# A change to a kernel

A Trainium2 kernel in Tile. Each change is traced through the code before it is run; then its result is given, and at the end why.

## The inputs

From the reference program:

~~~python
D_MODEL = 1024
BATCH = 1
SEQ = 512
DEPTH = 1
DEC_BATCH = 8
DEC_SEQ = 8
PAST_LEN = 4096
PAGE_SIZE = 128
N_HEADS = 8
HEAD_DIM = 64
N_KV = 2
HPG = N_HEADS // N_KV
D_ATT = N_HEADS * HEAD_DIM
KV_W = N_KV * HEAD_DIM
CMP_BLOCK = 32
CMP_STRIDE = 16
CMP_HIDDEN = 128
SLC_BLOCK = 64
N_SEL = 16
WINDOW = 512
Q_CHUNK = 32
S5_GROUP = 16
S5_STATE = 64
D_SSM = 512
N_SSM_GROUPS = D_SSM // S5_GROUP
N_BUCKETS = 32
MAX_DISTANCE = 128
ALPHA = (2 * DEPTH) ** 0.25
BETA = (8 * DEPTH) ** -0.25
LN_EPS = 1e-5
IN_WIDTHS = (D_ATT, KV_W, KV_W, KV_W, KV_W, KV_W, KV_W, 3 * N_HEADS, D_ATT, D_SSM, D_SSM, 2 * D_MODEL)
D_IN = sum(IN_WIDTHS)
kernel_name = 'nsa_s5_parallel_deepnorm_step'
~~~

The reference program's inputs, by name, type and shape:

~~~text
x_prompt: float32 [1, 512, 1024]
x_sample: float32 [8, 8, 1024]
cache_kv_cmp: float32 [1, 320, 128, 2, 2, 64]
cache_kv_slc: float32 [1, 320, 128, 2, 2, 64]
state_win_kv: float32 [1, 8, 512, 2, 2, 64]
state_ssm_re: float32 [1, 8, 32, 64]
state_ssm_im: float32 [1, 8, 32, 64]
page_table: int32 [8, 32]
rel_bias: float32 [32, 8]
w_in: float32 [1, 1024, 4888]
cmp_w1: float32 [1, 2, 32, 64, 128]
cmp_b1: float32 [1, 2, 128]
cmp_w2: float32 [1, 2, 128, 64]
cmp_b2: float32 [1, 2, 64]
cmp_pos: float32 [1, 2, 32, 64]
ssm_a_re: float32 [1, 32, 64]
ssm_a_im: float32 [1, 32, 64]
ssm_log_dt: float32 [1, 32]
ssm_b_re: float32 [1, 32, 64, 16]
ssm_b_im: float32 [1, 32, 64, 16]
ssm_c_re: float32 [1, 32, 16, 64]
ssm_c_im: float32 [1, 32, 16, 64]
ssm_d: float32 [1, 32, 16]
ssm_glu_w: float32 [1, 2, 512, 512]
ssm_glu_b: float32 [1, 2, 512]
w_att_out: float32 [1, 512, 1024]
w_ssm_out: float32 [1, 512, 1024]
w_o: float32 [1, 1024, 1024]
ln_g: float32 [1, 1024]
ln_b: float32 [1, 1024]
~~~

## The kernel

This version passes the check below. Parts that the changes do not touch are left out, as marked.

~~~python
import math
from contextlib import ExitStack
import numpy as np
import concourse.bass as bass
import concourse.tile as tile
from concourse import mybir
F = mybir.dt.float32
FR = mybir.dt.float32r
I32 = mybir.dt.int32
AF = mybir.ActivationFunctionType
OP = mybir.AluOpType
AX = mybir.AxisListType
PSUM = bass.MemoryType.PSUM
DRAM = bass.MemoryType.DRAM
DM = 1024
SEQ = 512
NB = 8
NT = 8
TOK = SEQ + NB * NT
NH = 8
HD = 64
ALPHA = 2.0 ** 0.25
NEG = -1e30
LZ = 640
NCB = 255
ZST = 3
EARLY = 2
OFF_Q, OFF_KV, OFF_ZA, OFF_U, OFF_ZS, OFF_GM = 0, 512, 1304, 1816, 2328, 2840
def _buckets(dist):
    n = np.maximum(dist, 0)
    nf = np.maximum(n, 1).astype(np.float32)
    large = 16 + (np.log(nf / np.float32(16)) / np.float32(math.log(8.0)) * np.float32(16)).astype(np.int32)
    return np.where(n < 16, n, np.minimum(large, 31))
# ... lines 34 to 38 left out
    def put(where, name, a):
        a = np.asarray(a, np.float32).reshape(a.shape[0], -1)
        full = np.zeros((128, a.shape[1]), np.float32)
        full[:a.shape[0]] = a
        start = sum(c.shape[1] for c in where)
        where.append(full)
        at[name] = (start, start + a.shape[1])
# ... lines 46 to 70 left out
def rr(ap, pat, **kw):
    return ap.rearrange(pat, **kw)
class Hybrid:
    def __init__(self, ctx, tc, A, O, stop=None, dbg=None):
        self.ctx, self.tc, self.nc, self.A, self.O = ctx, tc, tc.nc, A, O
        self.dbg = dbg or {}
        self.stop = stop
    def pool(self, name, bufs=1, side=None, space=None, ctx=None):
        kw = {}
        if space is not None:
            kw["space"] = space
        else:
            kw["side"] = side
        if space is not DRAM:
            kw["reuse_waits"] = "tile"
        return (ctx or self.ctx).enter_context(self.tc.tile_pool(name=name, bufs=bufs, **kw))
    def act(self, out, in_, func=AF.Copy, **kw):
        return self.nc.scalar.activation(out, in_, func, **kw)
    def after(self, ins, *others):
        for o in others:
            self.tc.add_manual_dep(ins.ins, o.ins.name, mybir.DependencyInfo(mybir.DependencyClass.Sync, mybir.DependencyReason.DATA))
    def split(self, hi, lo, src, scale=None, lo_eng=None):
        nc = self.nc
        eng = lo_eng or nc.vector
        if scale is None:
            self.act(hi, src)
            eng.tensor_tensor(lo, src, hi.bitcast(F), op=OP.subtract)
        else:
            self.act(hi, src, scale=scale)
            eng.scalar_tensor_tensor(lo, src, scale, hi.bitcast(F), op0=OP.mult, op1=OP.subtract)
    def mm3(self, out, lh, rh, start, stop, **kw):
        (lhi, llo), (rhi, rlo) = lh, rh
        mm = self.nc.tensor.matmul
        mm(out, lhi, rhi, start=start, stop=False, **kw)
        mm(out, lhi, rlo, start=False, stop=False, **kw)
        mm(out, llo, rhi, start=False, stop=stop, **kw)
    def tr(self, out, in_):
        k = in_.shape[0]
        return self.nc.tensor.transpose(out, in_, self.ident[:k, :k])
    def psum(self, tag, shape, name=None):
        return self.ps.tile(shape, F, name=name or ("p_" + tag), tag=tag, bufs=self.psbufs[tag])
    def bank(self):
        self.turn += 1
        return self.psum(self.banks[self.turn % len(self.banks)], [128, 512])
    def tap(self, name, ap):
        if name in self.dbg:
            self.nc.sync.dma_start(self.dbg[name], ap)
# ... lines 118 to 160 left out
    def constants(self):
        nc, A, cp = self.nc, self.A, self.cp
        self.c1 = cp.tile([128, _CST.shape[1]], F, name="cst")
        nc.sync.dma_start(self.c1[:], A["cst"])
        def c(name, k=128):
            a, b = _AT[name]
            return self.c1[:k, a:b]
        self.ident, self.ob, self.hm, self.cmod, self.i16 = c("ident"), c("ob"), c("hm"), c("cmod"), c("i16")
        self.c4 = c("c4")
    def tables(self):
        nc, A, cp = self.nc, self.A, self.cp
        tp = self.p0
        c2 = tp.tile([128, _CST2.shape[1]], F, name="cst2")
        nc.sync.dma_start(c2[:], A["cst2"])
        def c(name, k=128):
            a, b = _AT[name]
            return c2[:k, a:b]
        rel = tp.tile([33, 8], F, name="relx")
        nc.sync.dma_start(rel[0:32, :], A["rel_bias"])
        nc.vector.memset(rel[32:33, :], 1.0)
        v = tp.tile([8, LZ], F, name="vtab")
# ... lines 182 to 185 left out
        self.vD = self.dr.tile([8, LZ], F, name="vD")
        nc.gpsimd.dma_start(self.vD[:], v[:])
        vd = self.vD[:]
        btr = tp.tile([128, 136], F, name="btr")
# ... lines 190 to 192 left out
        bts = cp.tile([128, 136], F, name="bts")
# ... lines 194 to 196 left out
        self.bc = cp.tile([128, NCB], F, name="bc")
        nc.vector.tensor_copy(self.bc[:, 0:247], self.rel31.to_broadcast([128, 247]))
        nc.vector.tensor_copy(self.bc[:, 247:255], rr(bts[:, 0:128], "p (n s) -> p n s", s=16)[:, :, 15])
        self.bw = cp.tile([128, 4, 128], F, name="bw")
# ... lines 201 to 203 left out
        self.bl = cp.tile([128, 16, 8], F, name="bl")
        nc.vector.tensor_copy(self.bl[:], rr(bts[:, 0:128], "p (c s) -> p s c", s=16))
        self.bn = cp.tile([128, 4, 64], F, name="bn")
# ... lines 207 to 211 left out
        pt = tp.tile([32, 8], I32, name="pt")
        with nc.allow_non_contiguous_dma("page table"):
            nc.sync.dma_start(pt[:], rr(A["page_table"], "b p -> p b"))
        ptf = tp.tile([32, 8], F, name="ptf")
# ... lines 216 to 219 left out
        fi = tp.tile([128, 2, 8], F, name="fi")
        nc.vector.tensor_scalar(fi[:], pi[:], 8.0, self.cmod, op0=OP.mult, op1=OP.add)
        self.idx = cp.tile([128, 2, 8], I32, name="idx")
        nc.vector.tensor_copy(self.idx[:], fi[:])
        self.idx2 = cp.tile([128, 2, 2, 8], I32, name="idx2")
        for h in range(2):
            nc.vector.tensor_scalar(self.idx2[:, h], fi[:], 2.0, float(h), op0=OP.mult, op1=OP.add)
        px = tp.tile([32, 8, 8], F, name="ptx")
# ... lines 228 to 231 left out
        self.idx4 = cp.tile([128, 8, 8], I32, name="idx4")
# ... lines 233 to 235 left out
    def load_x(self):
        nc, A, pa = self.nc, self.A, self.pa
        self.xTh = pa.tile([128, 8, TOK], FR, name="xTh")
        self.xTl = pa.tile([128, 8, TOK], FR, name="xTl")
        self.xTs = pa.tile([128, 8, 64], F, name="xTs")
        z = self.p0.tile([128, 128], F, name="zero")
        nc.vector.memset(z[:], 0.0)
        pz = self.psum("ca", [128, 128])
        def warm(n, *behind):
            for _ in range(n):
                mm = nc.tensor.matmul(pz[:], z[:], z[:], start=True, stop=True)
                self.after(mm, *behind)
        warm(10)
        for i in range(5):
            m = 128 if i < 4 else 64
            src = rr(A["x_prompt"], "o (i p) c -> (o i) p c", p=128)[i] if i < 4 else rr(A["x_sample"], "b t c -> (b t) c")
            x = self.p0.tile([128, DM], F, name="xp", tag="xp", bufs=5)
# ... lines 253 to 268 left out
    def w_raw(self, pieces, cut=1):
        w = self.pc.tile([128, 8, 264], F, name="wraw", tag="raw", bufs=2)
        at = 0
        for c, m in pieces:
            for k in range(cut):
                ks = slice(8 // cut * k, 8 // cut * (k + 1))
                self.wdma = self.nc.sync.dma_start(w[:, ks, at:at + m], rr(self.A["w_in"], "(k p) c -> p k c", p=128)[:, ks, c:c + m])
            at += m
        return w
    def w_split(self, w, n, paired=False, cut=1, eng=None):
        self.wn += 1
        hi, lo = ((self.pa, self.pc)[self.wn % 2].tile([128, 8, 264], FR, name=nm, tag=nm, bufs=1) for nm in ("whi", "wlo"))
# ... lines 281 to 309 left out
    def inproj_u(self):
        nc, pa = self.nc, self.pa
        self.uD = self.dr.tile([TOK, 512], F, name="uD")
        for j in range(2):
            raw = self.wu if j == 0 else self.w_raw([(OFF_U + 256, 256)])
            hi, lo = self.w_split(raw, 256, cut=2 - j)
            def put(i, p):
                n = 256 if i < 4 else 128
                st = pa.tile([128, TOK], F, name="ust", tag="zst", bufs=ZST)
                self.act(st[:, 0:n], p[:, :n])
                dst = self.uD[i * 128:min(i * 128 + 128, TOK), j * 256:(j + 1) * 256]
                nc.gpsimd.dma_start(dst if i < 4 else rr(dst, "t (h c) -> h t c", h=2), st[:, 0:n])
            self.natural(raw, hi, lo, 256, put)
    def inproj_kv(self):
        nc, A, O, cp, pa = self.nc, self.A, self.O, self.cp, self.pa
        kvc = [pa.tile([128, TOK], F, name="kvc", tag="zst", bufs=ZST) for _ in range(2)]
        self.kvn = self.pk.tile([128, 4, 536], F, name="kvn")
        self.kvs = cp.tile([64, 792], F, name="kvs")
        self.kvD = self.dr.tile([SEQ, 256], F, name="kvD")
# ... lines 329 to 331 left out
            def put(i, p):
                if i == 4:
                    for h in range(2):
                        self.act(self.kvs[:, 264 * j + 132 * h:264 * j + 132 * (h + 1)], p[h * 64:(h + 1) * 64, :132])
                elif j:
                    self.act(self.kvn[:, i, 264 * j - 256:264 * j + 8], p[:, :264])
                else:
                    self.act(kvc[i // 2][:, i % 2 * 256:i % 2 * 256 + 256], p[:, :256])
                    self.act(self.kvn[:, i, 0:8], p[:, 256:264])
# ... lines 341 to 345 left out
        self.gp = cp.tile([128, 4, 24], F, name="gp")
        self.gs = cp.tile([64, 24], F, name="gs")
# ... lines 348 to 350 left out
    def kv_out(self):
        nc, A, O = self.nc, self.A, self.O
        for a in range(2):
            nc.scalar.dma_start(rr(O[3 + a], "d o (i p) k g e -> p (d o i) (k g e)", p=128), self.kvn[:, :, a * 256:(a + 1) * 256])
            nc.scalar.dma_start(rr(O[7 + a], "d b t k g e -> (d b t) (k g e)"), self.kvs[:, a * 256:(a + 1) * 256])
        win = rr(O[9], "d b w k g e -> (d b) w (k g e)")
        for b in range(NB):
            nc.scalar.dma_start(win[b, 504:512, :], self.kvs[b * 8:(b + 1) * 8, 512:768])
    def proj(self, hi, lo, u, put):
        for hf in range(2):
            p = self.bank()
            s = slice(hf * 288, hf * 288 + 288)
            c = slice(u * 128, (u + 1) * 128)
            for k in range(8):
                self.mm3(p[:, :288], (hi[:, k, c], lo[:, k, c]), (self.xTh[:, k, s], self.xTl[:, k, s]), k == 0, k == 7)
            put(s, p[:, :288])
    def inproj_q(self):
        nc, cp, pa = self.nc, self.cp, self.pa
        self.qs = self.pk.tile([128, 2, 4, SEQ], FR, name="qs")
        self.grp = [slice(g * 64, (g + 1) * 64) for g in range(2)]
        self.qb = cp.tile([128, 4, 128], F, name="qb")
# ... lines 372 to 376 left out
                def put(s, p):
                    n = min(s.stop, SEQ) - s.start
                    t = slice(s.start, s.start + n)
                    for g in range(2):
                        a, b = self.grp[g], self.grp[1 - g]
                        self.act(self.qs[a, g, r, t], p[a, :n], scale=0.125)
                        nc.vector.scalar_tensor_tensor(self.qs[b, g, r, t], p[a, :n], 0.125, self.qs[a, g, r, t].bitcast(F),
                                                       op0=OP.mult, op1=OP.subtract)
                        if s.stop > SEQ:
                            c0 = g * 32 + r * 8
                            self.act(rr(self.qb[a], "p w (b c) -> p w b c", b=2)[:, :, :, c0:c0 + 8],
                                     rr(p[a, n:], "p (w b t) -> p w b t", w=4, b=2), scale=0.125)
                self.proj(hi, lo, u, put)
    def inproj_rest(self, first, last):
        nc, pa = self.nc, self.pa
        if not first:
            self.zD = self.dr.tile([8, 128, TOK], F, name="zD")
            self.gD = self.dr.tile([16, 128, TOK], F, name="gD")
        win = rr(self.O[9], "d b w k g e -> (d b) (w k g e)")
        old = rr(self.A["state_win_kv"], "b w k g e -> b (w k g e)")
        for j2 in range(first, last):
# ... lines 398 to 406 left out
            for u in range(2):
                j = 2 * j2 + u
                st = pa.tile([128, TOK], F, name="zst", tag="zst", bufs=ZST)
                def put(s, p):
                    self.act(st[:, s], p, AF.Tanh, scale=0.5)
                    if j < 8:
                        nc.vector.scalar_tensor_tensor(st[:, s], st[:, s], 1.0, p, op0=OP.add, op1=OP.mult)
                self.proj(hi, lo, u, put)
                (nc.sync if j < 8 else nc.gpsimd).dma_start(self.zD[j] if j < 8 else self.gD[j - 8], st[:])
    def s5(self):
        nc, A, O, p5 = self.nc, self.A, self.O, self.p5
        V, G = nc.vector, nc.gpsimd
        TT, TS, ST = V.tensor_tensor, V.tensor_scalar, V.scalar_tensor_tensor
        def t5(shape, name, tag=None, bufs=1):
            return p5.tile(shape, F, name=name, tag=tag or name, bufs=bufs)
# ... lines 422 to 444 left out
        self.kD = self.dr.tile([32, 16, 240], F, name="kD")
# ... lines 446 to 453 left out
        mg, ph, k, x, x2, sv, cv, t0, t1, t2 = (t[:] for t in w)
        magic = 1.5 * 2.0 ** 23
        ki_ = p5.tile([128, 32], I32, name="ki_")
# ... lines 457 to 486 left out
        TT(sv, sv, x, op=OP.mult)
        TT(sv, sv, x, op=OP.add)
# ... lines 489 to 498 left out
        TT(x, sv, sq, op=OP.mult)
# ... lines 500 to 502 left out
        TT(sv, sv, cq, op=OP.mult)
        TT(sv, sv, t2, op=OP.add)
# ... lines 505 to 527 left out
        def cmul(o, a, b, n):
            so, sa = slice(8 - o - n + 1, 9 - o), slice(8 - a - n + 1, 9 - a)
            br = pr[:, 8 - b:9 - b, :].to_broadcast([128, n, 32])
            bi = pi[:, 8 - b:9 - b, :].to_broadcast([128, n, 32])
            TT(tt[:, :n, :], pi[:, sa, :], bi, op=OP.mult)
            TT(pr[:, so, :], pr[:, sa, :], br, op=OP.mult)
            TT(pr[:, so, :], pr[:, so, :], tt[:, :n, :], op=OP.subtract)
            TT(tt[:, :n, :], pi[:, sa, :], br, op=OP.mult)
            TT(pi[:, so, :], pr[:, sa, :], bi, op=OP.mult)
            TT(pi[:, so, :], pi[:, so, :], tt[:, :n, :], op=OP.add)
# ... lines 538 to 540 left out
        def bc(t):
            return rr(t, "p (g o) -> p g o", o=1).to_broadcast([128, 32, 16])
# ... lines 543 to 559 left out
        def powers(dst, x, y, g0, m0, mn, step=1):
            tmp = t5([128, 8, 9, 16], "wb", "wb")
            def f(t):
                return rr(t[:, g0:g0 + 8, :], "p g (o c) -> p g o c", o=1).to_broadcast([128, 8, mn, 16])
            def q(t):
                v = t[:]
                return bass.AP(tensor=v.tensor, offset=v.offset + m0 * 32 + g0, ap=[v.ap[0], [1, 8], [32 * step, mn], [0, 16]])
            TT(tmp[:, :, :mn, :], f(y), q(pi), op=OP.mult)
            TT(dst, f(x), q(pr), op=OP.mult)
            TT(dst, dst, tmp[:, :, :mn, :], op=OP.add)
        U = t5([128, 32, 96], "U")
        X = t5([128, 73, 2, 16], "X")
# ... lines 572 to 607 left out
        self.yD = self.dr.tile([32, 128, 72], F, name="yD")
        kd = self.kD[:]
        def kern(b):
# ... lines 611 to 624 left out
            T = t5([128, 8, 128], "T", "wa", 2)
# ... lines 626 to 628 left out
            return ca, T
        def read(b, ca, T):
            g0 = b * 8
            Hg = t5([128, 8, 72], "Hg", "Hg", 1)
# ... lines 633 to 678 left out
        def swap(t):
            return bass.AP(tensor=t.tensor, offset=t.offset + 16, ap=list(t.ap)[:-2] + [[-16, 2], [1, 16]])
        def turn(dst, src, k, t, n):
            m = [rr(ak[:, j, k], "p (o r) g -> p o r g", o=1).to_broadcast([128, n, 2, 16]) for j in range(2)]
            G.tensor_tensor(t[:, 0, :n], m[0], src, op=OP.mult)
            G.tensor_tensor(t[:, 1, :n], m[1], swap(src), op=OP.mult)
            G.tensor_tensor(dst, dst, t[:, 0, :n], op=OP.add)
            G.tensor_tensor(dst, dst, t[:, 1, :n], op=OP.add)
# ... lines 687 to 702 left out
        hs = t5([128, 8, 2, 16], "hs")
        p = self.psum("S", [128, 2, 128])
        for j in range(2):
            self.tr(p[:, j, :], sn[:, j, :])
        V.tensor_copy(rr(hs[:], "p b r g -> p r b g"), rr(p[:], "p r (b g) -> p r b g", b=8))
        Z, Z2 = t5([128, 2, 8, 16], "Z", "s1", 2), t5([128, 2, 8, 16], "Z2", "s1", 2)
        for ri in range(2):
            m = [rr(ak[:, j, 0, ri], "p (o g) -> p o g", o=1).to_broadcast([128, 8, 16]) for j in range(2)]
            TT(Z[:, ri], hs[:, :, ri], m[0], op=OP.mult)
            TT(Z2[:, ri], hs[:, :, 1 - ri], m[1], op=OP.mult)
        TT(Z[:], Z[:], Z2[:], op=OP.add)
        TT(Z[:], Z[:], rr(X[:, 64:72], "p b r g -> p r b g"), op=OP.add)
# ... lines 715 to 721 left out
        for b in range(4):
            read(b, *kt[b])
            if b < 2:
                kt.append(kern(b + 2))
        pf = self.psum("S", [16, 2, 128])
        for ri in range(2):
# ... lines 728 to 732 left out
    def silu2(self, kv, h, n, pool, bufs=1):
        nc = self.nc
        hs = pool.tile([128, 2, n], F, name="hs", tag="hs", bufs=bufs)
        th = pool.tile([128, 2, n], F, name="hth", tag="hth", bufs=1)
        self.act(hs[:], h, AF.Identity, bias=self.hb[:, kv:kv + 1])
        self.act(th[:], hs[:], AF.Tanh, scale=0.5)
        nc.vector.scalar_tensor_tensor(hs[:], th[:], 1.0, hs[:], op0=OP.add, op1=OP.mult)
        return hs
    def cmp_weights(self):
        nc, A, cp = self.nc, self.A, self.cp
        self.hb = cp.tile([128, 2], F, name="hb")
        self.w2 = cp.tile([128, 2, 64], F, name="w2")
        self.kb2 = cp.tile([128, 1], F, name="kb2")
        self.vb2 = cp.tile([128, 128], F, name="vb2")
        self.b1 = cp.tile([128, 2], F, name="b1c")
        self.pos = cp.tile([128, 2, 2, 8], F, name="pos")
        nc.sync.dma_start(self.w2[:], rr(A["cmp_w2"], "k h d -> h k d"))
        for g in range(2):
            nc.sync.dma_start(self.kb2[g * 64:(g + 1) * 64], rr(A["cmp_b2"][0:1], "o d -> d o"))
            b2 = A["cmp_b2"]
            nc.sync.dma_start(self.vb2[:, g * 64:(g + 1) * 64],
                              bass.AP(tensor=b2.tensor, offset=b2.offset + 64, ap=[[0, 128], [1, 64]]))
        with nc.allow_non_contiguous_dma("small vectors"):
            nc.sync.dma_start(self.b1[:], rr(A["cmp_b1"], "k h -> h k"))
        for kv in range(2):
            pn, pt = (self.p5.tile([128, 8, 32], F, name=nm, tag="s1", bufs=2) for nm in ("pn", "pt"))
# ... lines 759 to 764 left out
    def load_w1(self, dst, kv, f):
        src = rr(self.A["cmp_w1"][kv], "(f a p) (e d) h -> f a d (p e) h", f=2, a=4, e=2)
        for a in range(4):
            self.nc.sync.dma_start(dst[a * 32:(a + 1) * 32], src[f, a])
    def blocks(self, out, in_):
        self.nc.vector.transpose(out=out, in_=in_)
    def prompt(self):
        nc, A, cp, pp = self.nc, self.A, self.cp, self.pp
        V = nc.vector
        self.banks = "mm", "mm", "ca"
        bt = pp.tile([128, 8, 512], F, name="bt")
        vd = self.vD[:]
        nc.gpsimd.dma_start(bt[:], bass.AP(tensor=vd.tensor, offset=vd.offset + 1, ap=[[1, 128], [LZ, 8], [1, 512]]))
        KT = pp.tile([128, 2, 2, 512], FR, name="kth"), pp.tile([128, 2, 2, 512], FR, name="ktl")
# ... lines 779 to 786 left out
        for kv in range(2):
            ch = pp.tile([128, 4, 2, 64], F, name="ch", tag="pt", bufs=4)
# ... lines 789 to 791 left out
            xt = pp.tile([128, 8, 66], F, name="xt", tag="xt", bufs=2)
            for g in range(2):
                self.blocks(xt[:, :, g * 32:(g + 1) * 32], ch[:, :, g])
            V.tensor_copy(xt[:, :, 64:66], rr(self.pos[:, kv], "p f r -> p r f"))
            xts.append(xt)
        kczs = pp.tile([128, 2, 2, 32], FR, name="kczs")
        vcp = pp.tile([32, 128], F, name="vcp")
        nc.gpsimd.memset(vcp[:], 0.0)
        self.aD = self.dr.tile([128, 4, SEQ], F, name="aD")
        def first(kv):
            w = pp.tile([128, 16, 128], F, name="w1", tag="b8", bufs=3)
            for f in range(2):
                self.load_w1(w[:, 8 * f:8 * f + 8], kv, f)
            return w
# ... lines 806 to 814 left out
    def prompt_compress(self, kv, w1, xt, kczs, vcp):
        nc, pp = self.nc, self.pp
        V = nc.vector
# ... lines 818 to 822 left out
        ph = rr(ph[:, 0:64], "p (g n) -> p g n", g=2)[:, :, 0:31]
        sl = self.silu2(kv, ph, 31, pp)
        p2 = self.psum("S", [128, 128])
        if kv:
            for g in range(2):
                nc.tensor.matmul(p2[0:31, g * 64:(g + 1) * 64], sl[:, g, :], self.w2[:, 1, :], start=True, stop=True)
            V.scalar_tensor_tensor(vcp[0:31, :], p2[0:31, :], 0.5, self.vb2[0:31, :], op0=OP.mult, op1=OP.add)
            return
        kcz = pp.tile([128, 32], F, name="kcz", tag="bcp")
        nc.gpsimd.memset(kcz[:], 0.0)
        nc.gpsimd.memset(kczs[:, :, 1].bitcast(F), 0.0)
        for g in range(2):
            nc.tensor.matmul(p2[g * 64:(g + 1) * 64, 0:31], self.w2[:, 0, :], sl[:, g, :], start=True, stop=True)
        self.act(kcz[:, 0:31], p2[:, 0:31], AF.Identity, bias=self.kb2[:], scale=0.5)
        for g in range(2):
            a, b = self.grp[g], self.grp[1 - g]
# ... lines 839 to 841 left out
    def split_keys(self, hi, lo, src):
        for g in range(2):
            a, b = self.grp[g], self.grp[1 - g]
            self.act(hi[a, g], src[a])
            self.act(hi[b, g], src[a])
            self.nc.vector.tensor_tensor(lo[a, g], src[a], hi[a, g].bitcast(F), op=OP.subtract)
    def prompt_scores(self, out, g, r, q, hi, lo):
        mm, t = self.nc.tensor.matmul, slice(q, q + 128)
        mm(out, self.qs[:, g, r, t], hi, start=True, stop=False)
        mm(out, self.qs[:, g, r, t], lo, start=False, stop=True)
    def prompt_tile(self, i, KT, kczs, vcp, bt):
        nc, pp = self.nc, self.pp
        V = nc.vector
        def small(name, n=8):
            return pp.tile([128, n], F, name=name, tag=name, bufs=2)
# ... lines 857 to 861 left out
        for br in range(2):
            P4s = []
            for g in range(2):
                P4 = pp.tile([128, 4, 512], F, name="P4", tag="b8", bufs=3)
                P4s.append(P4)
                mx, sm = (small(nm)[:, 0:4] for nm in ("amx", "asm"))
                for r in range(4):
                    p = self.psum("S", [128, 512])
                    self.prompt_scores(p[:, :n], g, r, q0, KT[0][:, br, g, :n], KT[1][:, br, g, :n])
                    back = bass.AP(tensor=bv.tensor, offset=bv.offset + 512 * (g * 4 + r) + n - 1, ap=[bv.ap[0], [-1, n]])
                    V.tensor_tensor_reduce(out=P4[:, r, :n], in0=p[:, :n], in1=back, scale=1.0,
                                           scalar=NEG, op0=OP.add, op1=OP.max, accum_out=mx[:, r:r + 1])
                V.tensor_scalar(mx[:], mx[:], -1.0, None, op0=OP.mult)
                for r in range(4):
                    self.act(P4[:, r, :n], P4[:, r, :n], AF.Exp, bias=mx[:, r:r + 1], accum_out=sm[:, r:r + 1])
                V.reciprocal(sm[:], sm[:])
                V.tensor_tensor(sm[:], sm[:], rr(self.gp[:, i], "p (h k) -> p h k", k=3)[:, g * 4:g * 4 + 4, 1 + br], op=OP.mult)
                for r in range(4):
                    if r < 1:
                        self.act(P4[:, r, :n], P4[:, r, :n], scale=sm[:, r:r + 1])
                    else:
                        V.tensor_scalar(P4[:, r, :n], P4[:, r, :n], sm[:, r:r + 1], None, op0=OP.mult)
            for kt in range(i + 1):
                PTs = []
                for g in range(2):
# ... lines 887 to 889 left out
                    PT = pp.tile([128, 512], F, name="pt", tag="pt", bufs=4)
                    done = self.act(PT[:], pt[:])
                    PTs.append(PT)
                c0 = 256 * br + 128
                for g in range(2):
                    mm = nc.tensor.matmul(acc[gr[g]], self.kvn[:, kt, c0 + g * 64:c0 + (g + 1) * 64], PTs[g][:], start=br == 0 and kt == 0,
                                          stop=False, skip_group_check=True)
                    if g == 0:
                        self.after(mm, done)
            yield
        nb = min(31, 7 + 8 * i)
        bcp = pp.tile([128, 4, 2, 32], F, name="bcp", tag="bcp")
# ... lines 902 to 905 left out
        for r in range(4):
            for g in range(2):
                nc.tensor.matmul(p[:, r, g], self.qs[:, g, r, q0:q0 + 128], rr(kczs[:, g], "p k n -> p (k n)"), start=True, stop=True)
        pc = pp.tile([128, 8, 32], F, name="pc", tag="pc", bufs=1)
        pv = rr(p[:], "p r g n -> p (r g) n")
        V.tensor_tensor(pc[:], pv[:, :, 32:64], rr(bcp[:], "p r g n -> p (r g) n"), op=OP.add)
        V.tensor_tensor(pc[:], pc[:], pv[:, :, 0:32], op=OP.add)
        mx, sm = small("amx"), small("asm")
        V.tensor_reduce(mx[:], pc[:], axis=AX.X, op=OP.max)
        V.tensor_scalar(mx[:], mx[:], -1e28, None, op0=OP.max)
        def b32(t):
            return rr(t, "p (h o) -> p h o", o=1).to_broadcast([128, 8, 32])
# ... lines 918 to 927 left out
        for g in range(2):
# ... lines 929 to 931 left out
            pcTs.append(pp.tile([32, 512], F, name="pcT", tag="pt", bufs=4))
            done = self.act(pcTs[g][:], rr(pt[:], "n r q -> n (r q)"))
        for g in range(2):
            mm = nc.tensor.matmul(acc[gr[g]], vcp[:, gr[g]], pcTs[g][:], start=False, stop=True, skip_group_check=True)
            if g == 0:
                self.after(mm, done)
        st = pp.tile([128, 4, 128], F, name="ast", tag="ast", bufs=1)
# ... lines 939 to 941 left out
    def gather(self, out, cache, idx):
        src = rr(self.A[cache], "n (k s) v g d -> (n k) (s v g d)", s=out.shape[1])
        self.nc.gpsimd.indirect_dma_start(
            out=rr(out, "c s v g d -> c (s v g d)"), out_offset=None, in_=src,
            in_offset=bass.IndirectOffsetOnAxis(ap=idx, axis=0))
    def compress_setup(self):
        nc, A, pw = self.nc, self.A, self.pw
        self.w1s = [[pw.tile([128, 16, 128], FR, name=f"w1{nm}{kv}") for nm in ("h", "l")] for kv in range(2)]
        for kv, (hi, lo) in enumerate(self.w1s):
            raw = pw.tile([128, 16, 128], F, name="w1r", tag="xt", bufs=2)
# ... lines 952 to 956 left out
        for i in range(2):
            e = [pw.tile([128, 2, 2, 130], FR, name=f"ev{nm}{i}") for nm in ("h", "l")]
            for t in e:
                nc.gpsimd.memset(t[:].bitcast(F), 0.0)
            self.evs.append(e)
        for _ in self.compress_half(1, NB):
            pass
    def compress_gather(self, u):
        b, q = divmod(u, 4)
        G = self.pc.tile([128, 2, 4, 2, 2, 64], F, name="gc", tag="raw", bufs=2)
        for t in range(2):
            self.gather(G[:, t], "cache_kv_cmp", self.idx4[:, 2 * q + t, b:b + 1])
        return G
    def compress_rows(self, h):
        return [(self.pw if h else self.pc).tile([128, 8, 2, 128], F, name="xt", tag="xt" if h else nm, bufs=h + 1) for nm in ("whi", "wlo")]
    def compress_blocks(self, xs, u, G):
        for t in range(2):
            at = (2 * (u % 2) + t) * 32
            for kv in range(2):
                for g in range(2):
                    self.blocks(xs[kv][:, :, g, at:at + 32], G[:, t, :, kv, g])
                    yield
    def compress_half(self, j, ahead):
        xs = self.compress_rows(j % 2)
        self.xs.append(xs)
        for u in (2 * j, 2 * j + 1):
            yield from self.compress_blocks(xs, u, self.G.pop(0))
            if u + 2 < 4 * ahead:
                self.G.append(self.compress_gather(u + 2))
    def first_layer(self, kv, h, x, acc):
        for k2 in range(4):
            self.evn += 1
            xt = self.evs[self.evn % 2]
            self.split(xt[0][:, :, :, 1:129], xt[1][:, :, :, 1:129], x[:, 2 * k2:2 * k2 + 2])
            for r in range(2):
                for f in range(2):
                    wj = 8 * f + 2 * k2 + r
                    to, at, n = (126, 0, 130) if h and f else (128 * h, 1 + f, 128)
                    self.mm3(acc[:, :, to:to + n], (self.w1s[kv][0][:, wj, :], self.w1s[kv][1][:, wj, :]),
                             (xt[0][:, r, :, at:at + n], xt[1][:, r, :, at:at + n]),
                             h == 0 and wj == 0, h == 1 and wj == 15, skip_group_check=True)
            yield
    def second_layer(self, kv, sl, p2, out):
        nc, V = self.nc, self.nc.vector
        p2 = p2[:, kv]
        if kv == 0:
            for g in range(2):
                nc.tensor.matmul(rr(p2[g * 64:(g + 1) * 64], "p t d -> p (t d)")[:, 0:255], self.w2[:, 0, :], sl[:, g, :],
                                 start=True, stop=True)
            V.memset(out[:, 255:256], 0.0)
            self.act(out[:, 0:255], rr(p2, "p t d -> p (t d)")[:, 0:255], AF.Identity, bias=self.kb2[:], scale=0.5)
        else:
            for t in range(2):
                m = 128 - t
                for g in range(2):
                    nc.tensor.matmul(p2[:m, t, g * 64:(g + 1) * 64], sl[:, g, t * 128:t * 128 + m], self.w2[:, 1, :],
                                     start=True, stop=True)
                V.scalar_tensor_tensor(out[:m, t], p2[:m, t], 0.5, self.vb2[:m, :], op0=OP.mult, op1=OP.add)
    def compress(self, store):
        late = None
        for j in range(2 * NB):
            b, h = divmod(j, 2)
            w = b // 2
            rows = self.compress_half(j + 1, NB) if 0 < j < 2 * NB - 1 else iter(())
            if not h:
                accs = [self.psum("mm", [128, 2, 256]) for _ in range(2)]
            xs = self.xs.pop(0)
            for kv in range(2):
                for k, _ in enumerate(self.first_layer(kv, h, xs[kv], accs[kv])):
                    for _ in range(3 if kv + k == 0 else 2):
                        next(rows, None)
                    if k == 1 and late:
                        self.second_layer(*late)
                        late = None
                    if k == 3 and h:
                        if w not in store:
                            store[w] = [self.pb.tile([128, 2] + [256] * (1 - v) + [2, 128] * v, F, name=nm, tag=nm, bufs=1)
                                        for v, nm in enumerate(("kc", "vc"))]
                        sl = self.silu2(kv, accs[kv][:, :, 0:255], 255, self.pw, 2)
                        if not kv:
                            p2 = self.psum("ca", [128, 2, 2, 128])
                        late = kv, sl, p2, store[w][1][:, :, b % 2] if kv else store[w][0][:, b % 2]
                    yield
            for _ in rows:
                pass
        self.second_layer(*late)
    def attend_setup(self):
        nc, A, cp, pb = self.nc, self.A, self.cp, self.pb
        p = self.psum("tr", [128, 2, 64])
        for br in range(2):
            self.tr(p[:, br, :], self.kvs[:, 256 * (br + 1):256 * (br + 1) + 128])
        self.kn = pb.tile([128, 2, 64], F, name="kn")
        self.act(self.kn[:], p[:])
        selt = pb.tile([64, 4, 128], F, name="selt", tag="P", bufs=3)
        a, b = _AT["selt"]
        self.selt_dma = nc.sync.dma_start(rr(selt[:], "p q r -> p (q r)"), A["cst2"][0:64, a:b])
        p = self.psum("S", [128, 4, 24])
        for w in range(4):
            nc.tensor.matmul(p[:, w, :], selt[:, w, :], self.gs[:], start=True, stop=True)
        t = pb.tile([128, 4, 3, 8], F, name="gtmp", tag="pcs", bufs=1)
        self.gr = pb.tile([128, 4, 3], F, name="gr")
        for w in range(4):
            nc.vector.tensor_tensor(t[:, w], rr(p[:, w, :], "p (h k) -> p k h", k=3),
                                    rr(self.hm, "p (o h) -> p o h", o=1).to_broadcast([128, 3, 8]), op=OP.mult)
        nc.vector.tensor_reduce(rr(self.gr[:], "p w k -> p (w k)"), rr(t[:], "p w k h -> p (w k) h"), axis=AX.X, op=OP.add)
        self.ats = cp.tile([128, 4, 64], F, name="ats")
    def col(self, name, n=1):
        return self.pb.tile([128, n], F, name=name, tag=name, bufs=2)
    def pair_mm(self, out, keys, w, done=None):
        for b in range(2):
            r = slice(b * 64, (b + 1) * 64)
            mm = self.nc.tensor.matmul(out[r], self.qb[:, w, r], keys[b], start=True, stop=True)
            if b == 0 and done is not None:
                self.after(mm, done)
    def pv(self, acc, PT, vals, start, stop):
        for b in range(2):
            for g in range(2):
                r = slice(b * 64 + g * 32, b * 64 + g * 32 + 32)
                self.nc.tensor.matmul(acc[r], PT[:, r], vals(b)[:, g * 64:(g + 1) * 64], start=start, stop=stop, skip_group_check=True)
    def branch(self, w, keys, vals, groups, add, new, name, left=None):
        nc, pb = self.nc, self.pb
        V = nc.vector
        P = [pb.tile([128, 8, 128], F, name="P", tag="P", bufs=3) for _ in range((groups + 1) // 2)]
        def tiles(gi):
            return P[gi // 2][:, gi % 2 * 4:gi % 2 * 4 + 4]
        nadd = sum(len(add(gi)) for gi in range(groups)) + (new is not None)
        mx = self.col("mx" + name, nadd)
        at = 0
        for gi in range(groups + 1):
            if gi:
                was, done = kts, done_at
            if gi < groups:
                kts = []
                for b in range(2):
                    pk = self.psum("tr", [128, 512])
                    for k in range(4):
                        self.tr(pk[:, k * 128:k * 128 + 128], keys(b, gi * 4 + k))
                    kt = pb.tile([128, 512], F, name="kt", tag="kt", bufs=4)
                    done_at = self.act(kt[:], pk[:])
                    kts.append(kt[:])
            if gi:
                p = self.psum("S", [128, 4, 128])
                self.pair_mm(rr(p[:], "p k c -> p (k c)"), was, w, done)
                for c0, c1, m in add(gi - 1):
                    V.tensor_tensor_reduce(out=tiles(gi - 1)[:, :, c0:c1], in0=p[:, :, c0:c1], in1=m, scale=1.0, scalar=NEG,
                                           op0=OP.add, op1=OP.max, accum_out=mx[:, at:at + 1])
                    at += 1
            if gi < groups:
                yield 1
        if new is not None:
            p = self.psum("S", [128, 64])
            nc.tensor.matmul(p[:], self.qb[:, w, :], self.kn[:, new, :], start=True, stop=True)
            Pn = pb.tile([128, 64], F, name="Pn", tag="Pn", bufs=2)
            V.tensor_tensor_reduce(out=Pn[:], in0=p[:], in1=self.bn[:, w, :], scale=1.0, scalar=NEG,
                                   op0=OP.add, op1=OP.max, accum_out=mx[:, at:at + 1])
        nm = self.col("nm" + name)
        V.tensor_reduce(nm[:], mx[:], axis=AX.X, op=OP.max, negate=True)
        ng = (groups + 1) // 2
        sm = self.col("sm" + name, ng + (new is not None))
        for h in range(ng):
            v = P[h][:, 0:min(8, groups * 4 - h * 8)]
            self.act(v, v, AF.Exp, bias=nm[:], accum_out=sm[:, h:h + 1])
        if new is not None:
            self.act(Pn[:], Pn[:], AF.Exp, bias=nm[:], accum_out=sm[:, ng:ng + 1])
        s = self.col("s" + name)
        V.tensor_reduce(s[:], sm[:], axis=AX.X, op=OP.add)
        yield 3 if groups > 1 else 2
        acc = self.psum("acc", [128, 64])
        for gi in range(groups + 1):
            if gi:
                was = PT
            if gi < groups:
# ... lines 1129 to 1131 left out
                PT = pb.tile([128, 4, 128], F, name="pt", tag="pt", bufs=3)
                self.act(PT[:], pt[:])
            if gi == groups - 1 and new is not None:
                pt = self.psum("tr", [64, 128])
                self.tr(pt[:], Pn[:])
                pnt = pb.tile([64, 128], F, name="pnt", tag="pnt", bufs=2)
                self.act(pnt[:], pt[:])
            if gi:
                for k in range(4):
                    self.pv(acc, was[:, k], lambda b: vals(b, gi * 4 - 4 + k), gi == 1 and k == 0, gi == groups and k == 3 and new is None)
                if left:
                    left(gi)
            if gi < groups:
                yield 1
        if new is not None:
            c0 = 256 * (new + 1) + 128
            self.pv(acc, pnt[:], lambda b: self.kvs[:, c0:c0 + 128], False, True)
        t = pb.tile([128, 64], F, name="dg" + name, tag="diag", bufs=4)
        self.act(t[:], acc[:])
        return t, nm, s
    def window_gather(self, w):
        wn = self.pb.tile([128, 2, 4, 256], F, name="wn", tag="g8", bufs=5)
        self.nc.gpsimd.dma_start(rr(wn[:], "q b k c -> q b (k c)"),
                                 rr(self.A["state_win_kv"], "b (q k) v g d -> q b (k v g d)", k=4)[:, 2 * w:2 * w + 2])
        return wn
    def past_gather(self, w, t, h):
        out = []
        for b in range(2):
            out.append(self.pb.tile([128, 8, 2, 2, 64], F, name="g8", tag="g8", bufs=5))
            self.gather(out[-1][:], "cache_kv_slc", self.idx2[:, h, t, 2 * w + b:2 * w + b + 1])
        return out
    def window(self, w):
        wn = self.wn_rows
        out = yield from self.branch(w, lambda b, k: wn[:, b, k, 0:128], lambda b, k: wn[:, b, k, 128:256], 1,
                                     lambda gi: [(0, 128, self.bw[:])], 1, "w")
        if w < NB // 2 - 1:
            self.wn_rows = self.window_gather(w + 1)
        return out
    def attend(self, w, store):
        nc, A, pb = self.nc, self.A, self.pb
        V = nc.vector
        TT, TS, ST = V.tensor_tensor, V.tensor_scalar, V.scalar_tensor_tensor
        if w == NB // 2 - 1:
            ow, nw, sw = yield from self.window(w)
        kc, vc = store.pop(w)
        p = self.psum("S", [128, 256])
        self.pair_mm(p[:], [kc[:, b] for b in range(2)], w)
        pc = pb.tile([128, 256], F, name="pcs", tag="pcs", bufs=1)
        mx, sc = self.col("mxc"), self.col("smc")
        V.memset(pc[:, 255:256], 0.0)
        V.tensor_tensor_reduce(out=pc[:, 0:255], in0=p[:, 0:255], in1=self.bc[:], scale=1.0, scalar=NEG,
                               op0=OP.add, op1=OP.max, accum_out=mx[:])
        TS(mx[:], mx[:], -1.0, None, op0=OP.mult)
        self.act(pc[:, 0:255], pc[:, 0:255], AF.Exp, bias=mx[:], accum_out=sc[:])
        yield 2
        V.reciprocal(sc[:], sc[:])
        TS(pc[:, 0:255], pc[:, 0:255], sc[:], None, op0=OP.mult)
        p = self.psum("S", [128, 256])
        nc.tensor.matmul(p[:], self.ob, pc[:], start=True, stop=True)
        iv = pb.tile([128, 64, 4], F, name="iv", tag="iv", bufs=1)
        self.act(rr(iv[:], "p j i -> p (j i)"), p[:])
# ... lines 1193 to 1195 left out
        pct = pb.tile([128, 2, 128], F, name="pct", tag="pct", bufs=1)
# ... lines 1197 to 1203 left out
        V.max(out=m8[:], in_=a[:])
        V.match_replace(out=c[:], in_to_replace=m8[:], in_values=a[:], imm_value=-1.0)
        m8 = self.col("m8", 8)
        V.max(out=m8[:], in_=c[:])
        V.memset(m8[:, 5:8], -5.0)
        V.match_replace(out=a[:], in_to_replace=m8[:], in_values=c[:], imm_value=-1.0)
        TS(a[:], a[:], 0.0, NEG, op0=OP.is_ge, op1=OP.mult)
        mk = pb.tile([128, 64, 4], F, name="mk", tag="mk", bufs=1)
        TS(mk[:, 1:63, :], rr(a[:], "p (j o) -> p j o", o=1).to_broadcast([128, 62, 4]), self.rel31, None, op0=OP.add)
        V.tensor_copy(mk[:, 0, :], self.rel31.to_broadcast([128, 4]))
        ml = pb.tile([128, 16, 8], F, name="ml", tag="ml", bufs=2)
# ... lines 1215 to 1218 left out
        for t in range(2):
            m = 128 - t
            self.pv(acc, pct[:m, t], lambda b: vc[:m, t, b], t == 0, t == 1)
        oc = pb.tile([128, 64], F, name="dgc", tag="diag", bufs=4)
        self.act(oc[:], acc[:])
# ... lines 1224 to 1226 left out
        for t in range(2):
            G = self.past
            def left(gi):
                if gi % 2:
                    return
                if gi == 2:
                    self.past = []
                if t == 0:
                    self.past.append(self.past_gather(w, 1, gi // 2 - 1))
                elif w < NB // 2 - 1:
                    self.past.append(self.past_gather(w + 1, 0, gi // 2 - 1))
            def add(gi):
                m = rr(mkc[:, t * 128:(t + 1) * 128], "p (o c) -> p o c", o=1)
                if t == 0:
                    return [(0, 128, m.to_broadcast([128, 4, 128]))]
                return [(0, 120, m[:, :, 0:120].to_broadcast([128, 4, 120])), (120, 128, ml[:, gi * 4:gi * 4 + 4, :])]
            part, nm, sm = yield from self.branch(w, lambda b, k: rr(G[k // 8][b][:, k % 8, 0], "c g d -> c (g d)"),
                                                  lambda b, k: rr(G[k // 8][b][:, k % 8, 1], "c g d -> c (g d)"),
                                                  4, add, 0 if t == 1 else None, f"s{t}", left)
            parts.append(part)
            V.tensor_copy(nms[:, t:t + 1], nm[:])
            V.tensor_copy(ss[:, t:t + 1], sm[:])
            if t == 0 and w < NB // 2 - 1:
                ow, nw, sw = yield from self.window(w)
        yield 2
        f = self.col("f", 2)
        nmin = self.col("nmin")
        TT(nmin[:], nms[:, 0:1], nms[:, 1:2], op=OP.min)
        self.act(f[:], nms[:], AF.Exp, bias=nmin[:], scale=-1.0)
        TT(ss[:], ss[:], f[:], op=OP.mult)
        TT(ss[:, 0:1], ss[:, 0:1], ss[:, 1:2], op=OP.add)
# ... lines 1258 to 1263 left out
        o = pb.tile([128, 64], F, name="o", tag="o", bufs=2)
# ... lines 1265 to 1273 left out
    def weave(self, main, other, total, first=0):
        for i, n in enumerate(main):
            for _ in range(min(n, total) if i >= first else 0):
                next(other)
                total -= 1
        for _ in range(total):
            next(other)
    def sample(self, c0):
        store = {}
        self.py = self.pool("loads", side="left")
        with ExitStack() as c2:
            self.pb = self.pool("attend", side="left", ctx=c2)
            steps = self.compress(store)
            for _ in range(32):
                next(steps)
# ... lines 1289 to 1291 left out
            for w in range(3):
                self.weave(self.attend(w, store), steps, 32)
            for _ in steps:
                pass
            c0.close()
            with ExitStack() as c1:
                self.pd = self.pool("out", side="right", ctx=c1)
                steps = self.ssm_out()
                self.weave(self.attend(3, store), steps, 32, 4)
                next(steps, None)
                c2.close()
# ... lines 1303 to 1305 left out
    def weight_tiles(self):
        return [p.tile([128, 8, 128], d, name=nm, tag=nm, bufs=2)
                for p, nm, d in ((self.py, "or", F), (self.pd, "oh", FR), (self.pd, "ol", FR))]
    def weights(self, pieces):
        w, hi, lo = self.weight_tiles()
        at = 0
        for src, n in pieces:
            with self.tc.issue_after(self.selt_dma.ins):
                self.wdma = self.nc.sync.dma_start(w[:, at:at + n, :] if n > 1 else w[:, at, :], src)
            at += n
        self.split(hi[:, :at], lo[:, :at], w[:, :at])
        return hi, lo
    def ring(self, d=FR):
        t = self.pd.tile([128, 2 * TOK], d, name="ring", tag="ring", bufs=9)
        return t[:, 0:TOK], t[:, TOK:], t[:, SEQ:SEQ + 128]
    def pair(self, i):
        return [self.pd.tile([128, TOK], FR, name=f"{nm}{i}", tag=f"{nm}{i}")[:] for nm in ("ah", "al")]
    def scratch(self, name):
        return self.pd.tile([128, TOK], F, name=name, tag="w", bufs=6)
    def ssm_out(self):
        nc, A, pd = self.nc, self.A, self.pd
        V, G = nc.vector, nc.gpsimd
        TT, TS, ST = V.tensor_tensor, V.tensor_scalar, V.scalar_tensor_tensor
# ... lines 1329 to 1334 left out
        bg = pd.tile([128, 2, 4], F, name="bg")
# ... lines 1336 to 1339 left out
        for ct in range(4):
            y = self.py.tile([128, TOK], F, name="y", tag="y", bufs=4)
# ... lines 1342 to 1349 left out
        sh, sl = [], []
# ... lines 1351 to 1389 left out
    def output(self):
        nc, A, O, pd, pe = self.nc, self.A, self.O, self.pd, self.pe
        V, G = nc.vector, nc.gpsimd
        TT, TS, ST = V.tensor_tensor, V.tensor_scalar, V.scalar_tensor_tensor
        self.banks = "mm", "mm", "ca", "acc"
        ah, al = [], []
        zs = pd.tile([128, 4, NB * NT], F, name="zs")
# ... lines 1397 to 1399 left out
        for r in range(4):
            a = self.py.tile([128, TOK], F, name="a", tag="y", bufs=4)
# ... lines 1402 to 1434 left out
        WO = [[pe.tile([128, 8, 512], FR, name=nm, tag="wo", bufs=4) for nm in ("woh", "wol")] for _ in range(2)]
        for c in range(8):
            w = pe.tile([128, 8, 128], F, name="wor", tag="x", bufs=3)
# ... lines 1438 to 1441 left out
        lng, lnb = (pe.tile([128, DM], F, name=nm) for nm in ("lng", "lnb"))
# ... lines 1443 to 1445 left out
        eps = pe.tile([128, 1], F, name="eps")
        G.memset(eps[:], 1e-5)
        for i in (0, 4, 1, 2, 3):
            m = 128 if i < 4 else 64
            x = pe.tile([128, DM], F, name="x", tag="x", bufs=3)
# ... lines 1451 to 1454 left out
            st = pe.tile([128, 4, 6], F, name="st", tag="st", bufs=2)
# ... lines 1456 to 1472 left out
            mv = pe.tile([128, 2], F, name="mv", tag="mv", bufs=2)
            V.bn_aggr(out=mv[:m], in_=st[:m])
            rs = pe.tile([128, 1], F, name="rs", tag="rs", bufs=2)
# ... lines 1476 to 1484 left out
TCKW = {"schedule_with_timeline_sim": True}
_INS = ("x_prompt", "x_sample", "cache_kv_cmp", "cache_kv_slc", "state_win_kv", "state_ssm_re", "state_ssm_im",
# ... lines 1487 to 1489 left out
_WHOLE = ("x_prompt", "x_sample", "page_table", "rel_bias")
_KV = (2, 2, HD)
_OUTS = ((1, SEQ, DM), (NB, NT, DM), (1, 1, SEQ) + _KV, (1, 1, SEQ) + _KV, (1, 1, SEQ) + _KV, (1, 1, 32, 64), (1, 1, 32, 64),
         (1, NB, NT) + _KV, (1, NB, NT) + _KV, (1, NB, 512) + _KV, (1, NB, 32, 64), (1, NB, 32, 64))
def kernel(**inputs):
# ... lines 1495 to 1501 left out
    A = {}
    for name, a in arrays.items():
        ap = nc.dram_tensor(name, a.shape, mybir.dt.from_np(a.dtype), kind="ExternalInput").ap()
        A[name[3:] if name.startswith("in_") else name] = ap
    O = [nc.dram_tensor(f"out_{i}", shape, F, kind="ExternalOutput").ap() for i, shape in enumerate(_OUTS)]
# ... lines 1507 to 1511 left out
~~~

## The check

Each version is built for the chip and then run in the instruction-level simulator with its race detector on. The run must end, and the outputs must be finite and agree with the reference within bounds. A version can fail by a data race, a semaphore race, a deadlock, NaN or inf, wrong values, a read of memory that it has not written, or a refusal by the build. The simulator fills memory that was never written with NaN and refuses most reads of bytes that still belong to an earlier tile. Tile gives a tile its slot at its first write; tiles of one tag take their slots in the order in which the code first writes them, while other ready work may be reordered; a deadlock over slots is found when the kernel is built. The race detector takes semaphore waits and drains, with what follows from them, as order. Queue order serves between TensorE's matmuls and transposes, except in the row-tile case below; on another engine it does not order a compute instruction's write after an earlier compute instruction's read, whatever the distance. It also counts as data races, when nothing orders them, two engines on one PSUM bank and 32-partition quadrant, reads included; two matmuls from different row tiles of one tiling mode into one bank and quadrant; and two Pool instructions in which different Q7 cores both read or both write the same 16 partitions, the cores being counted from each operand's start partition. A wait on an engine's compute instruction covers its earlier compute instructions. Most reads of SBUF or PSUM bytes last written under another tensor's name are refused, padding included.

## Change 1, to the kernel above

~~~diff
--- before.py
+++ after.py
@@ -996,24 +996,29 @@
                              (xt[0][:, r, :, at:at + n], xt[1][:, r, :, at:at + n]),
                              h == 0 and wj == 0, h == 1 and wj == 15, skip_group_check=True)
             yield
-    def second_layer(self, kv, sl, p2, out):
+    def second_layers(self, layers):
         nc, V = self.nc, self.nc.vector
-        p2 = p2[:, kv]
-        if kv == 0:
+        p2 = self.psum("ca", [128, 512])
+        pk, pv = p2[:, 0:255], rr(p2[:, 256:512], "p (t d) -> p t d", t=2)
+        for kv, sl, _ in layers:
             for g in range(2):
-                nc.tensor.matmul(rr(p2[g * 64:(g + 1) * 64], "p t d -> p (t d)")[:, 0:255], self.w2[:, 0, :], sl[:, g, :],
-                                 start=True, stop=True)
-            V.memset(out[:, 255:256], 0.0)
-            self.act(out[:, 0:255], rr(p2, "p t d -> p (t d)")[:, 0:255], AF.Identity, bias=self.kb2[:], scale=0.5)
-        else:
+                if not kv:
+                    nc.tensor.matmul(pk[g * 64:(g + 1) * 64], self.w2[:, 0, :], sl[:, g, :], start=True, stop=True)
+                    continue
+                for t in range(2):
+                    m = 128 - t
+                    nc.tensor.matmul(pv[:m, t, g * 64:(g + 1) * 64], sl[:, g, t * 128:t * 128 + m], self.w2[:, 1, :],
+                                     start=True, stop=True)
+        for kv, _, out in layers:
+            if not kv:
+                V.memset(out[:, 255:256], 0.0)
+                self.act(out[:, 0:255], pk, AF.Identity, bias=self.kb2[:], scale=0.5)
+                continue
             for t in range(2):
                 m = 128 - t
-                for g in range(2):
-                    nc.tensor.matmul(p2[:m, t, g * 64:(g + 1) * 64], sl[:, g, t * 128:t * 128 + m], self.w2[:, 1, :],
-                                     start=True, stop=True)
-                V.scalar_tensor_tensor(out[:m, t], p2[:m, t], 0.5, self.vb2[:m, :], op0=OP.mult, op1=OP.add)
+                V.scalar_tensor_tensor(out[:m, t], pv[:m, t], 0.5, self.vb2[:m, :], op0=OP.mult, op1=OP.add)
     def compress(self, store):
-        late = None
+        late = []
         for j in range(2 * NB):
             b, h = divmod(j, 2)
             w = b // 2
@@ -1025,21 +1030,19 @@
                 for k, _ in enumerate(self.first_layer(kv, h, xs[kv], accs[kv])):
                     for _ in range(3 if kv + k == 0 else 2):
                         next(rows, None)
-                    if k == 1 and late:
-                        self.second_layer(*late)
-                        late = None
+                    if k == 1 and late and (b % 2 or not kv):
+                        self.second_layers(late)
+                        late = []
                     if k == 3 and h:
                         if w not in store:
                             store[w] = [self.pb.tile([128, 2] + [256] * (1 - v) + [2, 128] * v, F, name=nm, tag=nm, bufs=1)
                                         for v, nm in enumerate(("kc", "vc"))]
                         sl = self.silu2(kv, accs[kv][:, :, 0:255], 255, self.pw, 2)
-                        if not kv:
-                            p2 = self.psum("ca", [128, 2, 2, 128])
-                        late = kv, sl, p2, store[w][1][:, :, b % 2] if kv else store[w][0][:, b % 2]
+                        late.append((kv, sl, store[w][1][:, :, b % 2] if kv else store[w][0][:, b % 2]))
                     yield
             for _ in rows:
                 pass
-        self.second_layer(*late)
+        self.second_layers(late)
     def attend_setup(self):
         nc, A, cp, pb = self.nc, self.A, self.cp, self.pb
         p = self.psum("tr", [128, 2, 64])
~~~

### Trace

1. The diff, hunk by hunk.
- Hunk 1: `second_layer` becomes `second_layers(layers)`. It allocates its own PSUM tile `p2`, tag "ca", shape [128, 512], and views it as `pk` (columns 0:255) and `pv` (columns 256:512 as [2,128]). All matmuls come first, then the ScalarE read of `pk` and the VectorE reads of `pv`.
- Hunk 2: `late` becomes a list.
- Hunk 3: the flush condition becomes `k == 1 and late and (b % 2 or not kv)`. The `p2` allocation in `compress` is removed, and `late` is appended to. It touches tags "hs" (bufs 2), "hth" (bufs 1), "kc" and "vc" (bufs 1), "mm" and "ca".
- Hunk 4: the final flush calls `second_layers(late)`.

2. Layout. [128,512] fp32 is 2 KiB per partition, one bank, the same as the old [128,2,2,128]. The old kv=0 view was columns 0:255 and the old kv=1 view was columns 256:512, so `pk` and `pv` are the same columns. Operands and engines are unchanged, and PSUM use does not grow.

3. Flush schedule by hand. Each j has 8 steps: kv 0..1, k 0..3.
- j=1 (b=0, h=1): kv0,k3 appends K(0). At kv1,k1, `b % 2` is 0 and `not kv` is False, so nothing is flushed. kv1,k3 appends V(0).
- j=2 (b=1, h=0): kv0,k1 flushes [K(0), V(0)] in one call.
- j=3 (b=1, h=1): kv0,k3 appends K(1). kv1,k1 flushes [K(1)]. kv1,k3 appends V(1).
- j=4 (b=2): kv0,k1 flushes [V(1)], since `not kv` holds.
- j=5, 6: as j=1, 2, with [K(2), V(2)] flushed at j=6 kv0,k1.
- j=15: K(7) is flushed at kv1,k1, and V(7) by the final call.
Every layer is flushed exactly once. Only K of even b moves, from j=2b+1 kv1,k1 to j=2b+2 kv0,k1, which is four steps later.

4. Is every `kc`/`vc` write traced before `attend` reads it? `sample` takes 32 steps, which covers j=0..3 and leaves V(1) pending. The old code also left V(1) pending there and wrote it at j=4 kv0,k1, the second step of the weave. The new code flushes V(1) at that same step. K(0), V(0) and K(1) are traced by step 30, before `store.pop(0)` and `pair_mm`. For w=1 the weave runs j=4..7 to the end (`for _ in range(total): next(other)`), so K(2), V(2) and K(3) precede attend(1). V(3) falls two steps into attend(1), after `yield 2` and before `self.pv(acc, pct...vc...)`. V(7) is traced in `for _ in steps: pass`. No read moves ahead of its write.

5. Are two "hs" slots enough? `silu2(..., self.pw, 2)` gives bufs=2. For even b, sl K(b) and sl V(b) are live together until the flush at j=2b+2 kv0,k1. At that time sl V(b-1) has been read at j=2b kv0,k1, before K(b) is written at j=2b+1 kv0,k3. The next write, K(b+1), is at j=2b+3 kv0,k3, after the flush. At most two are live, and each slot's release depends only on work traced earlier.

6. Does the single "kc" slot deadlock? `store[1]` kc is first written by K(2): `V.memset(out[:, 255:256], 0.0)`, now at weave step 18 of attend(0) instead of step 14. The readers of kc(0) are the `pair_mm` at the start of attend(0), traced before either position. The first write of vc(1) is V(2) at step 18, unchanged. A later first write waits on nothing new.

7. "ca" slots. The old tile lived from K(b)'s matmuls to V(b)'s last read, four steps. Each new tile lives within one call: written by matmuls, read at once. Odd b takes two tiles in sequence. The second tile's matmuls wait for the release of the first, whose readers depend only on earlier work and the kc slot of step 6. The release depends on all accessors, so the ScalarE read of the K(1) tile is ordered before any write of the V(1) tile, even with one slot. The value of `psbufs["ca"]` is left out. `ssm_out` starts only after compress is exhausted.

8. Written-bits. Every matmul has `start=True, stop=True`. The Trainium skill, page "PSUM — Partial Sum Buffer", states that a first matmul clears the bits over the bank and quadrants but leaves the data. The `pv` matmuls therefore leave `pk` data readable, and nothing accumulates in this bank.

9. Unwritten bytes. In a K-only call just `pk` is written (both partition halves, columns 0:255) and just `pk` is read. In a V-only call `pv[:128,0]` and `pv[:127,1]` are written for both g, and `pv[:m, t]` reads exactly those. Column 255 and partition 127 of t=1 are never read. All reads are under the name of the tile just written.

10. Row tiles. The K matmuls contract over 128 partitions (`w2[:, 0, :]`, `sl[:, g, :]`) with outputs on partitions 0:64 and 64:128, which are column tiles. The V matmuls also contract over 128 partitions. All start at row 0, so queue order serves between them. The new order g, then t, writes disjoint columns.

11. Bank conflict in the combined call, the new adjacency. The order is 2 K matmuls, 4 V matmuls, the ScalarE `act` on `pk`, then two VectorE `scalar_tensor_tensor` on `pv`, all in one bank and all four quadrants. The same skill page warns that any two engines on one bank and quadrant collide, read against read included, even at disjoint columns. Three pairs need order:
- ScalarE read of `pk` against the TensorE writes of `pv`.
- ScalarE read against the VectorE reads. Data flow does not order these: the `memset` writes column 255 of kc, `act` writes 0:255.
- VectorE reads against TensorE, which is a true read-after-write.
In the old code the ScalarE read was ordered before the V matmuls only by Tile's bank-level tracking within one tensor, as the columns were disjoint. That tracking serializes any same-bank pair of two engines within a tensor, and `pk` and `pv` are both views of the one tile from `p2 = self.psum("ca", [128, 512])`. So `act` waits for the last V matmul and the VectorE reads wait for `act`. These waits follow trace order and form no cycle.

12. Weighing. The values are the same, every layer is flushed once and before its reader, and slots suffice. The riskiest new access is the VectorE read of `pv` directly after the ScalarE read of `pk` in one bank. The single allocation `p2 = self.psum("ca", [128, 512])` closes it by keeping both in one tensor. A residual risk is a race there if the tracking skips read-read pairs. The forecast is a pass.

Verdict before the run: it passes the check (chance of passing: 80 in 100).

### Result

The version passed the check. It also gave the right result on a Trainium2 chip.

## Why change 1 passed

A near version read memory that it had not written, or went out of bounds:

~~~text
RuntimeError: Attempt to read data for sbuf tensor kc_4853 (id: 387) accessed memory that's potentially conflicting with
  - qs_1713 (line 369, 
~~~

From that version to this one (the hunks that bear on the fault; one other is left out):

~~~diff
--- before.py
+++ after.py
@@ -1026,18 +1031,17 @@
                     for _ in range(3 if kv + k == 0 else 2):
                         next(rows, None)
-                    if k == 1 and kv == 0 and late:
-                        self.second_layers(*late)
-                        late = None
+                    if k == 1 and late and (b % 2 or not kv):
+                        self.second_layers(late)
+                        late = []
                     if k == 3 and h:
                         if w not in store:
                             store[w] = [self.pb.tile([128, 2] + [256] * (1 - v) + [2, 128] * v, F, name=nm, tag=nm, bufs=1)
                                         for v, nm in enumerate(("kc", "vc"))]
-                        hs[kv] = self.silu2(kv, accs[kv][:, :, 0:255], 255, self.pw, 2)
-                        if kv:
-                            late = *hs, store[w][0][:, b % 2], store[w][1][:, :, b % 2]
+                        sl = self.silu2(kv, accs[kv][:, :, 0:255], 255, self.pw, 2)
+                        late.append((kv, sl, store[w][1][:, :, b % 2] if kv else store[w][0][:, b % 2]))
                     yield
             for _ in rows:
                 pass
-        self.second_layers(*late)
+        self.second_layers(late)
     def attend_setup(self):
         nc, A, cp, pb = self.nc, self.A, self.cp, self.pb
~~~

The place most at risk is the order of the `kc` writes against their reader. The rule comes from the code: `sample` takes 32 steps of `compress` (j=0..3, 8 steps each), then `attend` runs `kc, vc = store.pop(w)` and `self.pair_mm(p[:], [kc[:, b] for b in range(2)], w)` before its first `yield`. Both halves of `kc` must be traced by then.

The line that keeps this right is `if k == 1 and late and (b % 2 or not kv):`. For odd b it flushes the keys at j=2b+1, kv=1, k=1; for b=1 that is step 24+4+2=30. Only even b is deferred, to j=2b+2 (step 18 for b=0), still inside the 32.

The near version has `if k == 1 and kv == 0 and late:` and sets `late` only under `if kv:`. The keys of b=1 are then written at j=4, step 34, after `pair_mm` is traced. `kc[:, 1]` is read before any write under that name; the message shows the bytes of `kc_4853` still belonging to `qs_1713`. The message names no instruction; the reader is likely the first `pair_mm`. On a chip the near version would read stale bytes (not run).

The ScalarE read of `pk` and VectorE reads of `pv` share one bank but one tile, and neither the check nor the chip run showed a collision.

The trace in hindsight. Steps 3 and 4 decided it: K(1) is flushed at step 30, before `store.pop(w)`, which is the order the near version loses. Step 4's placing of V(1) and V(3) before `self.pv(acc, pct[:m, t], ...)` follows from printed lines: the first `yield 2` of `attend` makes `weave` take the two steps that flush them. The weave that runs j=4..7 in that step is the one of attend(0), which prepares the data for w=1. Step 7 did not need the unprinted `psbufs["ca"]`: its argument holds even with one slot. Step 11 rested on the builder serializing two engines on one bank within a tile. Its claim that the old code ordered the ScalarE read before the V matmuls only by that tracking is not shown: those matmuls read `sl`, which `silu2` makes through ScalarE instructions traced after that read, and if they are also issued after it, the wait for `sl` covers that read too, since a wait on an engine's compute instruction covers its earlier compute instructions. The pass with the race detector on settles that doubt for this build, read against read included. Step 12 ranked the bank first; the near version's run shows the flush order as the place that breaks.

To carry over. When a change defers or batches writes inside a generator that is woven with its consumer, count the steps by hand and check that every slice the consumer reads (here both halves of `kc`) is written in trace order before that read.
